# A change to a kernel

A Trainium2 kernel in Tile for eight cores. Each change is traced through the code before it is run; then its result is given, and at the end why.

## The inputs

From the reference program:

~~~python
D_MODEL = 1024
BATCH = 1
SEQ = 1024
DEPTH = 1
N_META = 16
BLOCK = 128
META_PAD = BLOCK - N_META
RET_HEADS = 4
RET_DK = D_MODEL // 8
RET_DV = D_MODEL // 4
DIFF_HEADS = 8
DIFF_HD = D_MODEL // 16
DIFF_VD = 2 * DIFF_HD
CONV_WIDTH = D_MODEL
CONV_K = 3
N_BRANCH = 3
BRANCH_W = D_MODEL
D_FF = 4 * D_MODEL
EPS = 1e-6
NEG_INF = -1e30
IN_WIDTHS = (RET_HEADS * RET_DK, RET_HEADS * RET_DK, RET_HEADS * RET_DV, RET_HEADS * RET_DV,
             2 * DIFF_HEADS * DIFF_HD, 2 * DIFF_HEADS * DIFF_HD, DIFF_HEADS * DIFF_VD,
             CONV_WIDTH, CONV_WIDTH, CONV_WIDTH, N_BRANCH * D_MODEL)
D_IN = sum(IN_WIDTHS)
kernel_name = "hybrid_retention_diffattn_shortconv_block"
_drawn_inputs = setup_float32
def setup_float32(seed: int = 0) -> dict:
    key = jax.random.key(0)
    ks = jax.random.split(key, 13)
    nrm = jax.random.normal
    f32 = jnp.float32
    return {
        "x": nrm(ks[0], (BATCH, SEQ, D_MODEL), f32),
        "meta_tokens": nrm(ks[1], (N_META, D_MODEL), f32),
        "norm1_w": 1.0 + 0.02 * nrm(ks[2], (DEPTH, D_MODEL), f32),
        "w_in": nrm(ks[3], (DEPTH, D_MODEL, D_IN), f32) * D_MODEL ** -0.5,
        "conv_w": nrm(ks[4], (DEPTH, CONV_K, CONV_WIDTH), f32) * CONV_K ** -0.5,
        "diff_lambda": 0.1 * nrm(ks[5], (DEPTH, 4, DIFF_HD), f32),
        "diff_subln_w": 1.0 + 0.02 * nrm(ks[6], (DEPTH, DIFF_VD), f32),
        "w_branch": nrm(ks[7], (DEPTH, N_BRANCH, BRANCH_W, D_MODEL), f32) * BRANCH_W ** -0.5,
        "w_out": nrm(ks[8], (DEPTH, D_MODEL, D_MODEL), f32) * D_MODEL ** -0.5,
        "norm2_w": 1.0 + 0.02 * nrm(ks[9], (DEPTH, D_MODEL), f32),
        "w_up": nrm(ks[10], (DEPTH, D_MODEL, D_FF), f32) * D_MODEL ** -0.5,
        "w_down": nrm(ks[11], (DEPTH, D_FF, D_MODEL), f32) * D_FF ** -0.5,
        "final_norm_w": 1.0 + 0.02 * nrm(ks[12], (D_MODEL,), f32),
    }
def setup_float32(seed=0):
    import zlib
    import numpy as np
    out = dict(_drawn_inputs(seed))
    spreads = {}
    factors = {'diff_subln_w': 7.148, 'norm2_w': 3.545, 'final_norm_w': 2.875}
    for name, (base, spread) in spreads.items():
        noise = np.random.default_rng([zlib.crc32(name.encode()), seed]).standard_normal(out[name].shape)
        drawn = base * np.exp(spread * noise) if base else spread * noise
        out[name] = __import__('jax').numpy.asarray(drawn.astype(out[name].dtype))
    for name, factor in factors.items():
        out[name] = (out[name] * factor).astype(out[name].dtype)
    return out
def setup_inputs():
    return {k: jnp.asarray(v).astype(jnp.bfloat16) for k, v in setup_float32(0).items()}
~~~

## The kernel

This version passes the check below.

~~~python
import contextlib
import numpy as np
import ml_dtypes
import concourse.bass as bass
import concourse.tile as tile
from concourse import mybir
from concourse.libnrt import ArmIdentity, get_dma_mask_from_physical
BF = mybir.dt.bfloat16
F32 = mybir.dt.float32
ACT = mybir.ActivationFunctionType
ALU = mybir.AluOpType
AX = mybir.AxisListType
T = 1040
NM = 16
EPS = 1e-6
NB = 8
GRP = [list(range(8))]
def input_shard_spec():
    return {"conv_w": (None, None, ("core_a", "core_b", "hbm"))}
def _chip_peers():
    arms = [ArmIdentity(k, n=512) for k in range(512)]
    at = {(a.node_id_4, a.logical): a.pa for a in arms}
    return {int(a): [at[a.node_id_4, a.logical - a.logical % 8 + r] for r in range(8)] for a in arms}
def _consts():
    bf = ml_dtypes.bfloat16
    sq = np.zeros((128, 256), np.float32)
    sq[:, 0:128] = np.eye(128)
    q = np.arange(128)
    sq[:, 128:256] = np.where(q[:, None] >= q[None, :], 0.0, -1e30)
    pos = np.arange(T, dtype=np.float64)
    kaug = np.zeros((8, 2, T), np.float64)
    for h in range(8):
        slope = 2.0 ** (-(h + 1))
        kaug[h, 0] = slope * 32 * (pos // 32)
        kaug[h, 1] = slope * (pos % 32)
    ret = np.zeros((8, 128, 260), np.float32)
    i = np.arange(128, dtype=np.float64)
    for c in range(8):
        h = c // 2
        lg = np.log1p(-np.exp2(-5.0 - h))
        d = i[None, :] - i[:, None]
        ks = 128.0 ** -0.5
        ret[c, :, 0:128] = np.where(d >= 0, ks * np.exp(lg * np.maximum(d, 0)), 0.0)
        ret[c, :, 128:256] = np.exp(lg * (i + 1.0))[None, :]
        ret[c, :, 256] = ks * np.exp(lg * (127.0 - i))
        ret[c, :, 257] = np.exp(lg * 128.0)
        ret[c, 0:16, 258] = ks * np.exp(lg * (127.0 - np.arange(112, 128)))
    return sq.astype(bf), kaug.astype(bf), ret
def kernel(tc, ins, outs):
    nc = tc.nc
    out = outs[0]
    x = ins["x"]
    w_in = ins["w_in"]
    sq_np, kaug_np, ret_np = _consts()
    sq_d = nc.inline_tensor(sq_np, name="c_sq")
    kaug_d = nc.inline_tensor(kaug_np, name="c_kaug")
    ret_d = nc.inline_tensor(ret_np, name="c_ret")
    peers = _chip_peers()
    with tc.tile_pool(name="cst", bufs=1) as cst, \
         tc.tile_pool(name="xch", bufs=1) as xch, \
         tc.tile_pool(name="wst2", bufs=1) as wst2, \
         contextlib.ExitStack() as ctx:
        sq = cst.tile([128, 256], BF, name="sq")
        ident = sq[:, 0:128]
        mbias = sq[:, 128:256]
        rows = cst.tile([32, 128], BF, name="rows")
        colw = cst.tile([128, 32], F32, name="colw")
        rsl = cst.tile([128, 4], F32, name="rsl")
        gate = cst.tile([128, 1], BF, name="gate")
        mhalf = cst.tile([128, 1], F32, name="mhalf")
        ones = cst.tile([128, 128], BF, name="ones")
        gin = xch.tile([128, 8, 3, 128], BF, name="gin")
        din = xch.tile([128, 8, 128], BF, name="din")
        cin = xch.tile([128, 8, 128], BF, name="cin")
        rin = xch.tile([128, 8, 2, 128], BF, name="rin")
        qk = xch.tile([128, 2, T], BF, name="qk")
        def big():
            return wst2.tile([128, 8, 1024], BF, name="big", tag="big", bufs=6)
        nc.gpsimd.memset(mhalf[:], -0.5)
        nc.gpsimd.memset(ones[:], 1.0 / 256)
        def rstd_of(pool, ms, p, tag):
            r = pool.tile([128, 1], F32, name=tag, tag=tag, bufs=4)
            nc.gpsimd.tensor_tensor(r[0:p], ms, mhalf[0:p, 0:1], ALU.pow)
            return r
        with tc.tile_pool(name="sB", bufs=1, side="right") as sB, \
             tc.tile_pool(name="ps", bufs=1, space=bass.MemoryType.PSUM) as ps, \
             tc.collective(replica_groups=GRP, shared_outs=[gin[:], din[:], cin[:], rin[:], qk[:]], sems=5) as cc:
            sem_g, sem_d, sem_c, sem_r, sem_x = cc.sems
            poolA = tc.tile_pool(name="sA", bufs=1, side="left")
            s1 = poolA.__enter__()
            def proj_ps():
                return ps.tile([128, 512], F32, name="pj", tag="pj", bufs=2)
            def tr_ps(tag="trp"):
                return ps.tile([128, 1024], BF, name="trp", tag=tag, bufs=2)
            def xtile(name):
                return s1.tile([128, T], BF, name=name, tag="xt", bufs=4)
            def xtileB(name):
                return sB.tile([128, T], BF, name=name, tag="xtb", bufs=4)
            nc.scalar.dma_start(out=sq[:], in_=sq_d[:, :])
            xs = [s1.tile([128, 2, T], BF, name="xs", tag="S", bufs=2) for i in range(2)]
            xt = [xtile("xt")] + [xs[i // 2][:, i % 2, :] for i in range(4)] + [xtileB("xt") for t in range(4)]
            for t in (1, 2, 0, 3, 4):
                src = ins["meta_tokens"][:, :] if t == 0 else x[0, (t - 1) * 128:t * 128, :]
                nc.sync.dma_start(out=xt[t][0:(NM if t == 0 else 128), 0:1024], in_=src)
            nc.scalar.dma_start(out=rows[0:8, :], in_=ins["norm1_w"][0, :].rearrange("(k p) -> k p", p=128))
            nc.gpsimd.dma_start(out=rows[8:16, :], in_=ins["norm2_w"][0, :].rearrange("(k p) -> k p", p=128))
            nc.gpsimd.dma_start(out=rows[16:19, :], in_=ins["conv_w"][0, :, :])
            nc.gpsimd.dma_start(out=rows[19:20, :], in_=ins["diff_subln_w"][:, :])
            pid = nc.sync.partition_id()
            off = pid * 128
            hoff = (pid // 2) * 128
            wv = w_in[0].rearrange("(k p) n -> p k n", p=128)
            def wtile(pool, tag, bufs, *cols):
                w = pool.tile([128, 8, sum(c[2] for c in cols)], BF, name="w", tag=tag, bufs=bufs)
                at = 0
                for o, b, sz in cols:
                    nc.sync.dma_start(out=w[:, :, at:at + sz], in_=wv[:, :, bass.ds(o + b, sz)])
                    at += sz
                return w
            kq = [s1.tile([128, T], BF, name=f"kq{m}") for m in range(2)]
            qq = [s1.tile([128, 1024], BF, name=f"qq{m}") for m in range(2)]
            for m in range(2):
                nc.vector.memset(qq[m][64:66, :], 1.0)
            rc = s1.tile([128, 260], F32, name="rc")
            w_dq = wtile(s1, "A", 2, (off, 3072, 128))
            w_dk = wtile(s1, "A", 2, (off, 4096, 128))
            w_v = wtile(s1, "wv", 1, (off, 1024, 128), (off, 5120, 128))
            for t in range(5, 9):
                nc.sync.dma_start(out=xt[t][:, 0:1024], in_=x[0, (t - 1) * 128:t * 128, :])
            for m in range(2):
                nc.sync.dma_start(out=kq[m][64:66, :], in_=kaug_d[bass.ds(pid, 1), :, :].rearrange("a r t -> (a r) t"))
            lamt = s1.tile([128, 256], BF, name="lamt", tag="AT", bufs=2)
            nc.sync.dma_start(out=lamt[:], in_=ins["diff_lambda"][0].rearrange("a b -> (a b)").partition_broadcast(128))
            w_rx = wtile(sB, "wc", 2, (hoff + (pid % 2) * 512, 0, 128))
            nc.sync.dma_start(out=rc[:], in_=ret_d[bass.ds(pid, 1), :, :].rearrange("a p n -> (a p) n"))
            w_rg = wtile(sB, "wc", 2, (off, 2048, 128))
            wbr = {}
            def load_wbr(b):
                wbr[b] = big()
                nc.sync.dma_start(out=wbr[b][:], in_=ins["w_branch"][0, b].rearrange("(k p) n -> p k n", p=128))
            w_g = [wtile(sB, "xtb", 4, (pid * 384, 9216 + i * 128, 128)) for i in range(3)]
            w_cb = wtile(sB, "xtb", 4, (off, 6144, 128))
            load_wbr(1)
            load_wbr(0)
            w_cc = wtile(sB, "wc", 2, (off, 7168, 128))
            load_wbr(2)
            w_cx = wtile(sB, "wc", 2, (off, 8192, 128))
            wout = big()
            nc.sync.dma_start(out=wout[:], in_=ins["w_out"][0].rearrange("(k p) n -> p k n", p=128))
            wupv = ins["w_up"][0].rearrange("(k p) n -> p k n", p=128)
            wdnv = ins["w_down"][0].rearrange("(k p) n -> p k n", p=128)
            wup = [big(), big()]
            nc.sync.dma_start(out=wup[0][:], in_=wupv[:, :, 0:1024])
            nc.sync.dma_start(out=wup[1][:], in_=wupv[:, :, 1024:2048])
            META, H0, H1 = (0, NM), (NM, 512), (NM + 512, 512)
            def projT(w, chunks, evac, wo=0):
                for (c0, n) in chunks:
                    pt = proj_ps()
                    for k in range(8):
                        nc.tensor.matmul(pt[:, 0:n], lhsT=w[:, k, wo:wo + 128], rhs=hT[:, k, c0:c0 + n],
                                         start=(k == 0), stop=(k == 7))
                    with tc.high_priority():
                        after = evac(pt, c0, n)
                    if after:
                        after()
            def ev_dq(pt, c0, n):
                nc.scalar.mul(qq[0][0:64, c0 - NM:c0 - NM + n], pt[0:64, 0:n], 0.125)
                nc.scalar.mul(qq[1][0:64, c0 - NM:c0 - NM + n], pt[64:128, 0:n], 0.125)
            def ev_dk(pt, c0, n):
                nc.vector.tensor_copy(kq[0][0:64, c0:c0 + n], pt[0:64, 0:n])
                nc.vector.tensor_copy(kq[1][0:64, c0:c0 + n], pt[64:128, 0:n])
            V = s1.tile([128, 9, 256], BF, name="V")
            def projV(t, eng):
                p = NM if t == 0 else 128
                c0 = 0 if t == 0 else NM + (t - 1) * 128
                pt = proj_ps()
                for k in range(8):
                    nc.tensor.matmul(pt[0:p, 0:256], lhsT=hT[:, k, c0:c0 + p], rhs=w_v[:, k, :], start=(k == 0), stop=(k == 7))
                if eng is nc.scalar:
                    nc.scalar.copy(V[0:p, t, :], pt[0:p, 0:256])
                else:
                    nc.vector.tensor_copy(V[0:p, t, :], pt[0:p, 0:256])
            qdT, kd = xtile("qdT"), xtile("kd")
            qT, kT = qk[:, 0, NM:T], qk[:, 1, :]
            intraT = rc[:, 0:128]
            qdec = rc[:, 128:256]
            rx = xtile("rx")
            def ev_rx(pt, c0, n):
                nc.scalar.copy(rx[:, c0:c0 + n], pt[:, 0:n])
            def exchange_qk():
                for arm in tc.SwitchCoreId([mybir.EngineType.Pool], n=512):
                    rank = arm.logical % 8
                    for to in (rank, rank ^ 1):
                        dst, me = peers[int(arm)][to], peers[int(arm)][rank]
                        mask = get_dma_mask_from_physical(me.phys, dst.phys)
                        assert mask.bit_count() == 16
                        cc.remote_dma(qk[:, rank % 2, :], rx[:], remote_sem=sem_x, pid=dst.pnc, routing_id=dst.rid, dma_engine_mask=mask)
                cc.wait_inc(sem_x, 32, acquire=[qk[:]])
            hT = sB.tile([128, 8, T], BF, name="hT")
            n1 = [colw[:, k:k + 1] for k in range(8)]
            cw = [colw[:, 16 + k:17 + k] for k in range(3)]
            sub_w = colw[:, 19:20]
            trb = {}
            def square(t, eng):
                p = NM if t == 0 else 128
                junk = s1.tile([128, T], BF, name="junk", tag="P", bufs=4)
                ss = s1.tile([128, 1], F32, name="ss", tag="ss", bufs=5)
                if eng is nc.scalar:
                    nc.scalar.activation(junk[0:p, 0:1024], xt[t][0:p, 0:1024], ACT.Square, accum_out=ss[0:p])
                else:
                    nc.vector.scalar_tensor_tensor(junk[0:p, 0:1024], xt[t][0:p, 0:1024], 1.0, xt[t][0:p, 0:1024],
                                                   op0=ALU.mult, op1=ALU.mult, accum_out=ss[0:p])
                nc.gpsimd.tensor_scalar(ss[0:p], ss[0:p], 1.0 / 1024, EPS, op0=ALU.mult, op1=ALU.add)
                nc.gpsimd.tensor_tensor(ss[0:p], ss[0:p], mhalf[0:p, 0:1], ALU.pow)
                return ss
            def scale(t, rs):
                p = NM if t == 0 else 128
                nc.vector.tensor_scalar_mul(xt[t][0:p, 0:1024], xt[t][0:p, 0:1024], rs[0:p])
            def trans(t):
                i = (t - 1) % 4
                if i == 0:
                    for q in range(4):
                        trb[q] = tr_ps("trp" if q < 2 else "sp")
                for k in range(8):
                    o = (k % 2) * 512 + i * 128
                    nc.tensor.transpose(trb[k // 2][:, o:o + 128], xt[t][:, k * 128:(k + 1) * 128], ident)
            def trans_evac(c0, on_act):
                for k in (0, 2, 1, 3, 4, 6, 5, 7):
                    src = trb[k // 2][:, (k % 2) * 512:(k % 2) * 512 + 512]
                    if k // 2 in on_act:
                        nc.scalar.activation(hT[:, k, c0:c0 + 512], src, ACT.Copy, scale=n1[k])
                    else:
                        nc.vector.tensor_scalar_mul(hT[:, k, c0:c0 + 512], src, n1[k])
            with tc.manual_schedule(engines={mybir.EngineType.PE, mybir.EngineType.Activation, mybir.EngineType.DVE, mybir.EngineType.Pool}):
                warm = ps.tile([128, 512], F32, name="ov", tag="ov", bufs=2)
                for i in range(40):
                    nc.tensor.matmul(warm[:, 0:128], lhsT=ones[:], rhs=ones[:], start=True, stop=True)
                cps = proj_ps()
                nc.tensor.matmul(cps[:, 0:8], lhsT=rows[0:8, :], rhs=ident[0:8, 0:8], start=True, stop=True)
                r1 = square(1, nc.scalar)
                r2 = square(2, nc.vector)
                nc.vector.tensor_copy(colw[:, 0:8], cps[:, 0:8])
                r3 = square(3, nc.scalar)
                scale(1, r1)
                trans(1)
                scale(2, r2)
                trans(2)
                r4 = square(4, nc.scalar)
                scale(3, r3)
                trans(3)
                r0 = square(0, nc.scalar)
                scale(4, r4)
                trans(4)
                scale(0, r0)
                trans_evac(NM, (1, 3))
                projT(w_dq, [H0], ev_dq)
                r5 = square(5, nc.scalar)
                mps = tr_ps("ov")
                for k in range(8):
                    nc.tensor.transpose(mps[:, k * 128:k * 128 + NM], xt[0][0:NM, k * 128:(k + 1) * 128], ident[0:NM, 0:NM])
                nc.vector.tensor_mul(hT[:, :, 0:NM], mps[:].rearrange("p (k c) -> p k c", k=8)[:, :, 0:NM],
                                     colw[:, 0:8].unsqueeze(2).to_broadcast([128, 8, NM]))
                r6 = square(6, nc.scalar)
                projT(w_dk, [H0, META], ev_dk)
                r7 = square(7, nc.scalar)
                projV(1, nc.vector)
                scale(5, r5)
                projV(2, nc.vector)
                r8 = square(8, nc.vector)
                trans(5)
                projV(3, nc.scalar)
                scale(6, r6)
                trans(6)
                projV(4, nc.scalar)
                scale(7, r7)
                trans(7)
                projV(0, nc.scalar)
                scale(8, r8)
                trans(8)
                trans_evac(NM + 512, (1, 3))
            projT(w_dq, [H1], ev_dq)
            projT(w_dk, [H1], ev_dk)
            for t in range(5, 9):
                projV(t, nc.scalar)
            cps = tr_ps()
            nc.tensor.transpose(cps[:, 0:20], rows[0:20, :], ident[0:20, 0:20])
            nc.vector.tensor_copy(colw[:, 8:19], cps[:, 8:19])
            nc.vector.tensor_scalar_mul(colw[:, 19:20], cps[:, 19:20], 0.8)
            lamp = s1.tile([128, 2, 64], F32, name="lamp", tag="A", bufs=2)
            lams = s1.tile([128, 4], F32, name="lams")
            lt = lamt[:].rearrange("p (a b c) -> p a b c", a=2, b=2)
            nc.vector.tensor_mul(lamp[:], lt[:, :, 0, :], lt[:, :, 1, :])
            nc.vector.reduce_sum(lams[:, 0:2], lamp[:], axis=AX.X)
            nc.scalar.activation(lams[:, 0:2], lams[:, 0:2], ACT.Exp)
            nc.vector.tensor_sub(lams[:, 2:3], lams[:, 1:2], lams[:, 0:1])
            nc.vector.tensor_scalar_add(lams[:, 2:3], lams[:, 2:3], -0.2)
            nlam = lams[:, 2:3]
            dsend = s1.tile([128, 8, 128], BF, name="dsend", tag="xt", bufs=4)
            bnds = [0, 400, 912, 1040]
            def attn_gen(b):
                n = NM + 128 * (b + 1)
                P = []
                s1t = []
                for m in range(2):
                    S = s1.tile([128, T], F32, name="S", tag="S", bufs=2)
                    mx = s1.tile([128, 4], F32, name="mx", tag="mx", bufs=4)
                    nch = 0
                    for ci in range(3):
                        lo, hi = bnds[ci], min(bnds[ci + 1], n)
                        if lo >= n:
                            break
                        nch += 1
                        sp = ps.tile([128, 512], F32, name="sp", tag="sp", bufs=2)
                        last = hi == n
                        nc.tensor.matmul(sp[:, 0:hi - lo], lhsT=qq[m][0:66, b * 128:(b + 1) * 128], rhs=kq[m][0:66, lo:hi],
                                         start=True, stop=not last)
                        if last:
                            nc.tensor.matmul(sp[:, n - 128 - lo:n - lo], lhsT=ident, rhs=mbias, start=False, stop=True)
                        nc.vector.tensor_scalar(S[:, lo:hi], sp[:, 0:hi - lo], 1.0, -3.0e38, op0=ALU.mult, op1=ALU.max,
                                                accum_out=mx[:, ci:ci + 1])
                    nmx = s1.tile([128, 1], F32, name="nmx", tag="nmx", bufs=4)
                    nc.vector.tensor_reduce(nmx[:], mx[:, 0:nch], axis=AX.X, op=ALU.max, negate=True)
                    Pm = s1.tile([128, T], BF, name="P", tag="P", bufs=4)
                    sm = s1.tile([128, 1], F32, name="sm", tag="sm", bufs=6)
                    nc.scalar.activation(Pm[:, 0:n], S[:, 0:n], ACT.Exp, bias=nmx[:], accum_out=sm[:])
                    P.append(Pm)
                    s1t.append(sm)
                cf = s1.tile([128, 4], F32, name="cf", tag="cf", bufs=3)
                nc.vector.reciprocal(cf[:, 0:1], s1t[1][:])
                nc.vector.scalar_tensor_tensor(cf[:, 1:2], s1t[0][:], nlam, cf[:, 0:1], op0=ALU.mult, op1=ALU.mult)
                A = s1.tile([128, T], BF, name="A", tag="A", bufs=2)
                nc.vector.scalar_tensor_tensor(A[:, 0:n], P[1][:, 0:n], cf[:, 1:2], P[0][:, 0:n], op0=ALU.mult, op1=ALU.add)
                yield
                AT = s1.tile([128, 9, 128], BF, name="AT", tag="AT", bufs=2)
                pt = tr_ps()
                for kb in range(b + 1):
                    nc.tensor.transpose(pt[:, kb * 128:(kb + 1) * 128], A[:, NM + kb * 128:NM + (kb + 1) * 128], ident)
                ptm = tr_ps()
                nc.tensor.transpose(ptm[0:NM, 0:128], A[:, 0:NM], ident)
                nc.any.tensor_copy(AT[:, 0:b + 1, :].rearrange("p a c -> p (a c)"), pt[:, 0:(b + 1) * 128])
                nc.any.tensor_copy(AT[0:NM, 8, :], ptm[0:NM, 0:128])
                yield
                ov = ps.tile([128, 512], F32, name="ov", tag="ov", bufs=2)
                nc.tensor.matmul(ov[:, 0:128], lhsT=AT[0:NM, 8, :], rhs=V[0:NM, 0, 128:256], start=True, stop=False)
                for kb in range(b + 1):
                    nc.tensor.matmul(ov[:, 0:128], lhsT=AT[:, kb, :], rhs=V[:, kb + 1, 128:256], start=False, stop=kb == b)
                oj = s1.tile([128, 128], BF, name="oj", tag="oj", bufs=1)
                nc.scalar.activation(oj[:], ov[:, 0:128], ACT.Square, accum_out=cf[:, 2:3])
                nc.gpsimd.tensor_scalar(cf[:, 3:4], s1t[0][:], s1t[0][:], EPS, op0=ALU.mult, op1=ALU.mult)
                nc.gpsimd.tensor_scalar(cf[:, 2:3], cf[:, 2:3], 1.0 / 128, cf[:, 3:4], op0=ALU.mult, op1=ALU.add)
                rs = rstd_of(s1, cf[:, 2:3], 128, "rsd")
                on = s1.tile([128, 128], BF, name="on", tag="on", bufs=2)
                nc.scalar.activation(on[:], ov[:, 0:128], ACT.Copy, scale=rs[:])
                yield
                po = tr_ps()
                nc.tensor.transpose(po[:, 0:128], on[:], ident)
                nc.scalar.activation(dsend[:, b, :], po[:, 0:128], ACT.Copy, scale=sub_w)
            def attn_block(b):
                for _ in attn_gen(b):
                    pass
            rsend = s1.tile([128, 8, 2, 128], BF, name="rsend", tag="wv", bufs=1)
            state = [None]
            def kdec(t0, t1):
                pk = tr_ps()
                for t in range(t0, t1):
                    p = NM if t == 0 else 128
                    c0 = 0 if t == 0 else NM + (t - 1) * 128
                    nc.tensor.transpose(pk[0:p, (t - t0) * 128:(t - t0 + 1) * 128], kT[:, c0:c0 + p], ident)
                f0 = t0
                if t0 == 0:
                    nc.vector.tensor_scalar_mul(kd[0:NM, 0:128], pk[0:NM, 0:128], rc[0:NM, 258:259])
                    f0 = 1
                nc.vector.tensor_scalar_mul(kd[:, f0 * 128:t1 * 128], pk[:, (f0 - t0) * 128:(t1 - t0) * 128], rc[:, 256:257])
            def ret_chunk(c):
                pkv = NM if c == 0 else 128
                kv = ps.tile([128, 512], F32, name="ov", tag="ov", bufs=2)
                nc.tensor.matmul(kv[:, 0:128], lhsT=kd[0:pkv, c * 128:(c + 1) * 128], rhs=V[0:pkv, c, 0:128], start=True, stop=True)
                stn = s1.tile([128, 128], F32, name="st", tag="st", bufs=2)
                if c == 0:
                    nc.vector.tensor_copy(stn[:], kv[:, 0:128])
                else:
                    nc.vector.scalar_tensor_tensor(stn[:], state[0][:], rc[:, 257:258], kv[:, 0:128], op0=ALU.mult, op1=ALU.add)
                state[0] = stn
                sb = s1.tile([128, 128], BF, name="sb", tag="sb", bufs=2)
                nc.gpsimd.tensor_copy(sb[:], stn[:])
                sc = ps.tile([128, 512], F32, name="ov", tag="ov", bufs=2)
                nc.tensor.matmul(sc[:, 0:128], lhsT=kT[:, NM + c * 128:NM + (c + 1) * 128], rhs=qT[:, c * 128:(c + 1) * 128],
                                 start=True, stop=True)
                scm = s1.tile([128, 128], BF, name="scm", tag="scm", bufs=2)
                nc.vector.tensor_mul(scm[:], sc[:, 0:128], intraT)
                yp = ps.tile([128, 512], F32, name="ov", tag="ov", bufs=2)
                nc.tensor.matmul(yp[:, 0:128], lhsT=V[:, c + 1, 0:128], rhs=scm[:], start=True, stop=False)
                nc.tensor.matmul(yp[:, 0:128], lhsT=sb[:], rhs=qdT[:, c * 128:(c + 1) * 128], start=False, stop=True)
                nc.any.tensor_copy(rsend[:, c, 0, :], yp[:, 0:128])
            projT(w_rx, [META, H0, H1], ev_rx)
            exchange_qk()
            for b in range(2):
                attn_block(b)
            for h in range(2):
                nc.vector.tensor_mul(qdT[:, h * 512:(h + 1) * 512].rearrange("p (c i) -> p c i", i=128),
                                     qT[:, h * 512:(h + 1) * 512].rearrange("p (c i) -> p c i", i=128),
                                     qdec.unsqueeze(1).to_broadcast([128, 4, 128]))
            kdec(0, 8)
            attn_block(2)
            for c in range(0, 3):
                ret_chunk(c)
            def ev_rg(pt, c0, n):
                b0 = (c0 - NM) // 128
                th = sB.tile([128, 512], F32, name="th", tag="th", bufs=2)
                nc.scalar.activation(th[:, 0:n], pt[:, 0:n], ACT.Tanh, scale=0.5)
                nc.vector.scalar_tensor_tensor(rsend[:, b0:b0 + 4, 1, :], th[:, 0:n].rearrange("p (s f) -> p s f", s=4), 1.0,
                                               pt[:, 0:n].rearrange("p (s f) -> p s f", s=4), op0=ALU.add, op1=ALU.mult)
            projT(w_rg, [H0, H1], ev_rg)
            attn_block(3)
            for c in range(3, 6):
                ret_chunk(c)
            attn_block(4)
            for c in range(6, 8):
                ret_chunk(c)
            cc.remote_dma_broadcast_einops(rin[:].rearrange("p s a f -> p s (a f)"), rsend[:].rearrange("p s a f -> p s (a f)"),
                                           remote_sem=sem_r, rearrange="R p S f -> S p R f")
            attn_block(5)
            a6, a7 = attn_gen(6), attn_gen(7)
            next(a6)
            next(a7)
            cbs = xtile("cbs")
            def ev_cb(pt, c0, n):
                nc.scalar.copy(cbs[:, c0 - NM:c0 - NM + n], pt[:, 0:n])
            projT(w_cb, [H0, H1], ev_cb)
            u = xtileB("u")
            def ev_cc(pt, c0, n):
                nc.scalar.copy(u[:, c0:c0 + n], pt[:, 0:n])
            projT(w_cc, [META, H0, H1], ev_cc)
            def ev_cx(pt, c0, n):
                nc.vector.tensor_mul(u[:, c0:c0 + n], pt[:, 0:n], u[:, c0:c0 + n])
                if c0 < NM:
                    return
                def chain():
                    o = slice(c0 - NM, c0 - NM + n)
                    yv = sB.tile([128, 512], BF, name="th", tag="th", bufs=2)
                    nc.vector.tensor_scalar_mul(yv[:], u[:, c0 - 2:c0 - 2 + n], cw[0])
                    nc.vector.scalar_tensor_tensor(yv[:], u[:, c0 - 1:c0 - 1 + n], cw[1], yv[:], op0=ALU.mult, op1=ALU.add)
                    nc.vector.scalar_tensor_tensor(yv[:], u[:, c0:c0 + n], cw[2], yv[:], op0=ALU.mult, op1=ALU.add)
                    nc.vector.tensor_mul(cbs[:, o], cbs[:, o], yv[:])
                return chain
            gsend = sB.tile([128, 8, 3, 128], BF, name="gsend")
            def gate_evac(gi):
                def ev_g(pt, c0, n):
                    th = sB.tile([128, 512], F32, name="th", tag="th", bufs=2)
                    nc.scalar.activation(th[:, 0:n], pt[:, 0:n], ACT.Tanh, scale=0.5)
                    b0 = (c0 - NM) // 128
                    nc.vector.tensor_scalar(gsend[:, b0:b0 + 4, gi, :], th[:].rearrange("p (s f) -> p s f", s=4), 0.5, 0.5,
                                            op0=ALU.mult, op1=ALU.add)
                return ev_g
            projT(w_g[0], [H0, H1], gate_evac(0))
            projT(w_cx, [META, H0, H1], ev_cx)
            with tc.manual_schedule(engines={mybir.EngineType.PE}):
                next(a6)
                next(a6)
                projT(w_g[1], [H0], gate_evac(1))
                next(a6, None)
                cc.wait_inc(sem_r, 16, acquire=[rin[:]])
                yc = qk[:, 0, 0:1024].rearrange("p (a f) -> p a f", a=8)
                ysq = qk[:, 1, 0:1024].rearrange("p (a f) -> p a f", a=8)
                rv = rin[:].rearrange("p (h e) a f -> p e a h f", e=2)
                ycv = yc.rearrange("p (h e) f -> p e h f", e=2)
                yqv = ysq.rearrange("p (h e) f -> p e h f", e=2)
                def v4(t):
                    return t[:].rearrange("p (h f) -> p h f", h=4)
                pm = ps.tile([128, 512], F32, name="pj", tag="pj", bufs=2)
                for e in range(2):
                    i_pm = nc.tensor.matmul(pm[:], lhsT=ones[:], rhs=rv[:, e, 0], start=(e == 0), stop=(e == 1))
                for e in range(2):
                    nc.vector.tensor_sub(ycv[:, e], rv[:, e, 0], v4(pm))
                    nc.scalar.activation(yqv[:, e], ycv[:, e], ACT.Square)
                next(a7)
                projT(w_g[1], [H1], gate_evac(1))
                pv = ps.tile([128, 512], F32, name="pj", tag="pj", bufs=2)
                for h in range(4):
                    for e in range(2):
                        i_pv = nc.tensor.matmul(pv[:, h:h + 1], lhsT=ysq[:, 2 * h + e, :], rhs=ones[:, 0:1], start=(e == 0), stop=(e == 1))
                projT(w_g[2], [H0], gate_evac(2))
                next(a7)
                nc.vector.tensor_scalar(rsl[:, 0:4], pv[:, 0:4], EPS, None, op0=ALU.add)
                nc.gpsimd.tensor_tensor(rsl[:, 0:4], rsl[:, 0:4], mhalf[:].to_broadcast([128, 4]), ALU.pow)
                dg = sB.tile([128, 4, 128], BF, name="th", tag="th", bufs=2)
                for h in range(4):
                    nc.vector.tensor_scalar_mul(dg[:, h, :], ident, rsl[:, h:h + 1])
                rb = ps.tile([128, 512], F32, name="pj", tag="pj", bufs=2)
                nc.tensor.matmul(rb[:], lhsT=ones[:], rhs=dg[:].rearrange("p h f -> p (h f)"), start=True, stop=True)
                for e in range(2):
                    nc.vector.scalar_tensor_tensor(ycv[:, e], ycv[:, e], 128.0, v4(rb), op0=ALU.mult, op1=ALU.mult)
                    nc.vector.tensor_mul(rv[:, e, 0], ycv[:, e], rv[:, e, 1])
                projT(w_g[2], [H1], gate_evac(2))
                next(a7, None)
            csend = cbs[:, 0:1024].rearrange("p (s f) -> p s f", s=8)
            cc.remote_dma_broadcast_einops(cin[:], csend, remote_sem=sem_c, rearrange="R p S f -> S p R f")
            cc.remote_dma_broadcast_einops(din[:], dsend[:], remote_sem=sem_d, rearrange="R p S f -> S p R f")
            cc.remote_dma_broadcast_einops(gin[:].rearrange("p s a f -> p s (a f)"), gsend[:].rearrange("p s a f -> p s (a f)"),
                                           remote_sem=sem_g, rearrange="R p S f -> S p R f")
            nc.gpsimd.tensor_copy(gate[:], gsend[:, 7, 2, 127:128])
            poolA.__exit__(None, None, None)
            s2w = ctx.enter_context(tc.tile_pool(name="s2w", bufs=1, side="left", reuse_waits="tile"))
            late = [s2w.tile([128, 8, 1024], BF, name=f"late{i}") for i in range(3)]
            wup += late[0:2]
            for i in range(3):
                nc.gpsimd.tensor_copy(late[i][:, 0, 0:1], gate[:])
            cc.wait_inc(sem_c, 16, acquire=[cin[:]])
            cc.wait_inc(sem_g, 16, acquire=[gin[:]])
            cc.wait_inc(sem_d, 16, acquire=[din[:]])
        with tc.tile_pool(name="s2", bufs=1, side="right", reuse_waits="tile") as s2, \
             tc.tile_pool(name="ps2", bufs=1, space=bass.MemoryType.PSUM, reuse_waits="tile") as ps2:
            SP_ORDER = tc.manual_schedule(engines={mybir.EngineType.SP})
            SP_ORDER.__enter__()
            xr = s2.tile([128, 1024], BF, name="xr")
            fnw = s2.tile([128, 1024], BF, name="fnw")
            for t in (xr, fnw):
                nc.gpsimd.tensor_copy(t[:, 0:1], gate[:])
            nc.sync.dma_start(out=xr[:], in_=x[0, bass.ds(off, 128), :])
            nc.sync.dma_start(out=fnw[:], in_=ins["final_norm_w"][:].partition_broadcast(128))
            nc.sync.dma_start(out=late[0][:], in_=wupv[:, :, 2048:3072])
            nc.sync.dma_start(out=late[1][:], in_=wupv[:, :, 3072:4096])
            nc.sync.dma_start(out=late[2][:], in_=wdnv[:, 0:8, :])
            wdn = late[2:]
            for i in range(1, 4):
                w = big()
                nc.sync.dma_start(out=w[:], in_=wdnv[:, i * 8:(i + 1) * 8, :])
                wdn.append(w)
            SP_ORDER.__exit__(None, None, None)
            def pb():
                return ps2.tile([128, 512], F32, name="pb", tag="pb", bufs=4)
            ginf = gin[:].rearrange("p s a f -> p (s a f)")
            acc = s2.tile([128, 1024], F32, name="acc")
            mT = s2.tile([128, 8, 128], BF, name="mT")
            mTf = mT[:].rearrange("p k f -> p (k f)")
            def branch(bi, b, act):
                for jh in range(2):
                    pt = pb()
                    for jj in range(4):
                        j = jh * 4 + jj
                        for k in range(8):
                            nc.tensor.matmul(pt[:, jj * 128:(jj + 1) * 128], lhsT=wbr[b][:, k, j * 128:(j + 1) * 128],
                                             rhs=act[:, k, :], start=(k == 0), stop=(k == 7))
                    sl = slice(jh * 512, (jh + 1) * 512)
                    g = ginf[:, b * 1024 + jh * 512:b * 1024 + (jh + 1) * 512]
                    if bi == 0:
                        nc.vector.tensor_mul(acc[:, sl], pt[:], g)
                    else:
                        tm = s2.tile([128, 512], F32, name="tm", tag="tm", bufs=2)
                        nc.vector.tensor_mul(tm[:], pt[:], g)
                        nc.vector.tensor_add((mTf if bi == 2 else acc)[:, sl], tm[:], acc[:, sl])
            branch(0, 2, cin)
            branch(1, 0, rin[:, :, 0])
            branch(2, 1, din)
            x1 = s2.tile([128, 1024], F32, name="x1")
            h2 = s2.tile([128, 1024], BF, name="h2", tag="h2")
            h2T = s2.tile([128, 8, 128], BF, name="h2T")
            sst = s2.tile([128, 12], F32, name="sst")
            jk = s2.tile([128, 512], BF, name="jk", tag="jk", bufs=2)
            for j in range(2):
                sl = slice(j * 512, (j + 1) * 512)
                pt = pb()
                for k in range(8):
                    nc.tensor.matmul(pt[:], lhsT=mT[:, k, :], rhs=wout[:, k, sl], start=(k == 0), stop=(k == 7))
                nc.vector.tensor_add(h2[:, sl], pt[:], xr[:, sl])
                nc.vector.tensor_add(x1[:, sl], pt[:], xr[:, sl])
                pt2 = ps2.tile([128, 1024], BF, name="pt2", tag="pt2", bufs=1)
                for k in range(4):
                    nc.tensor.transpose(pt2[:, k * 128:(k + 1) * 128], h2[:, j * 512 + k * 128:j * 512 + (k + 1) * 128], ident)
                for k in range(4):
                    kk = j * 4 + k
                    if k % 2 == 0:
                        nc.vector.tensor_scalar_mul(h2T[:, kk, :], pt2[:, k * 128:(k + 1) * 128], colw[:, 8 + kk:9 + kk])
                    else:
                        nc.scalar.activation(h2T[:, kk, :], pt2[:, k * 128:(k + 1) * 128], ACT.Copy, scale=colw[:, 8 + kk:9 + kk])
            for j in range(2):
                nc.scalar.activation(jk[:], x1[:, j * 512:(j + 1) * 512], ACT.Square, accum_out=sst[:, j:j + 1])
            nc.vector.tensor_add(sst[:, 2:3], sst[:, 0:1], sst[:, 1:2])
            nc.vector.tensor_scalar(sst[:, 2:3], sst[:, 2:3], 1.0 / 1024, EPS, op0=ALU.mult, op1=ALU.add)
            nc.vector.reciprocal(sst[:, 3:4], sst[:, 2:3])
            uT = s2.tile([128, 32, 128], BF, name="uT")
            for f4 in range(8):
                pt = pb()
                for fi in range(4):
                    f = f4 * 4 + fi
                    for k in range(8):
                        nc.tensor.matmul(pt[:, fi * 128:(fi + 1) * 128], lhsT=wup[f // 8][:, k, (f % 8) * 128:(f % 8 + 1) * 128],
                                         rhs=h2T[:, k, :], start=(k == 0), stop=(k == 7))
                rl = s2.tile([128, 512], F32, name="rl", tag="rl", bufs=2)
                nc.scalar.activation(rl[:], pt[:], ACT.Relu)
                nc.vector.tensor_mul(uT[:, f4 * 4:(f4 + 1) * 4, :].rearrange("p a c -> p (a c)"), rl[:], rl[:])
            x2 = s2.tile([128, 1024], F32, name="x2")
            parts = [(0, 512), (512, 256), (768, 256)]
            pd = [ps2.tile([128, 512], F32, name=f"pd{i}") for i in range(3)]
            def down(pi, f):
                c0, n = parts[pi]
                nc.tensor.matmul(pd[pi][:, 0:n], lhsT=uT[:, f, :], rhs=wdn[f // 8][:, f % 8, c0:c0 + n], start=(f == 0), stop=(f == 31))
            for f in range(24):
                for pi in range(3):
                    down(pi, f)
            for pi, (c0, n) in enumerate(parts):
                for f in range(24, 32):
                    down(pi, f)
                nc.vector.scalar_tensor_tensor(x2[:, c0:c0 + n], pd[pi][:, 0:n], sst[:, 3:4], x1[:, c0:c0 + n], op0=ALU.mult, op1=ALU.add)
                jk = s2.tile([128, 512], BF, name="jk", tag="jk", bufs=2)
                nc.scalar.activation(jk[:, 0:n], x2[:, c0:c0 + n], ACT.Square, accum_out=sst[:, 4 + pi:5 + pi])
            nc.vector.tensor_scalar(sst[:, 7:8], sst[:, 4:5], sst[:, 5:6], EPS * 1024, op0=ALU.add, op1=ALU.add)
            nc.vector.tensor_scalar(sst[:, 8:9], sst[:, 7:8], sst[:, 6:7], 1.0 / 1024, op0=ALU.add, op1=ALU.mult)
            rs3 = rstd_of(s2, sst[:, 8:9], 128, "rs3")
            fo = s2.tile([128, 4, 256], BF, name="fo")
            ev = wst2.tile([128, 4, 8, 256], BF, name="ev", tag="big", bufs=6)
            outv = out[0].rearrange("(r p) (c f) -> p c r f", p=128, c=4)
            for c in range(4):
                nc.vector.scalar_tensor_tensor(fo[:, c, :], x2[:, c * 256:(c + 1) * 256], rs3[:], fnw[:, c * 256:(c + 1) * 256],
                                               op0=ALU.mult, op1=ALU.mult)
            with tc.collective(replica_groups=GRP, shared_outs=[ev[:]], sems=4) as c2:
                for arm in tc.SwitchCoreId([mybir.EngineType.Pool], n=512):
                    rank = arm.logical % 8
                    dst = peers[int(arm)][0]
                    masks = [get_dma_mask_from_physical(p.phys, dst.phys) for p in peers[int(arm)]]
                    for c in range(4 if rank else 0):
                        c2.remote_dma(ev[:, c, rank, :], fo[:, c, :], remote_sem=c2.sems[c], pid=dst.pnc, routing_id=dst.rid,
                                      dma_engine_mask=masks[rank])
                    if rank == 0:
                        c2.wait_entry_barrier(synchronizes=[ev[:]])
                        for c in range(4):
                            c2.wait_inc(c2.sems[c], sum(m.bit_count() for m in masks[1:]), acquire=[ev[:, c]])
            with tc.If(pid == 0):
                nc.sync.dma_start(out=out[0, 0:128, :], in_=fo[:].rearrange("p c f -> p (c f)"))
                for c in range(4):
                    nc.sync.dma_start(out=outv[:, c, 1:8], in_=ev[:, c, 1:8])
~~~

## The check

Each version is built for the chip and then run in the instruction-level simulator with its race detector on. The run must end, and the outputs must be finite and agree with the reference within bounds. A version can fail by a data race, a semaphore race, a deadlock, NaN or inf, wrong values, a read of memory that it has not written, or a refusal by the build. The simulator fills memory that was never written with NaN and refuses most reads of bytes that still belong to an earlier tile. Tile gives a tile its slot at its first write; tiles of one tag take their slots in the order in which the code first writes them, while other ready work may be reordered; a deadlock over slots is found when the kernel is built.

## Change 1, to the kernel above

~~~diff
--- before.py
+++ after.py
@@ -530,7 +530,7 @@
             def pb():
                 return ps2.tile([128, 512], F32, name="pb", tag="pb", bufs=4)
             ginf = gin[:].rearrange("p s a f -> p (s a f)")
-            acc = s2.tile([128, 1024], F32, name="acc")
+            acc = s2.tile([128, 1024], F32, name="acc", tag="acc", bufs=1)
             mT = s2.tile([128, 8, 128], BF, name="mT")
             mTf = mT[:].rearrange("p k f -> p (k f)")
             def branch(bi, b, act):
@@ -557,41 +557,69 @@
             h2T = s2.tile([128, 8, 128], BF, name="h2T")
             sst = s2.tile([128, 12], F32, name="sst")
             jk = s2.tile([128, 512], BF, name="jk", tag="jk", bufs=2)
+            po = [ps2.tile([128, 512], F32, name="pd", tag=f"pd{j}", bufs=1) for j in range(2)]
+            th2 = [ps2.tile([128, 4, 128], BF, name="th2", tag=t, bufs=1) for t in ("pt2", "pd2")]
+            def out_mm(j, ks):
+                for k in ks:
+                    nc.tensor.matmul(po[j][:], lhsT=mT[:, k, :], rhs=wout[:, k, j * 512:(j + 1) * 512], start=(k == 0), stop=(k == 7))
+            def h2_piece(q):
+                j = q // 2
+                sl = slice(q * 256, (q + 1) * 256)
+                nc.vector.tensor_add(h2[:, sl], po[j][:, (q % 2) * 256:(q % 2 + 1) * 256], xr[:, sl])
+                tp = th2[q % 2][:, j * 2:j * 2 + 2, :]
+                for k in range(2):
+                    nc.tensor.transpose(tp[:, k, :], h2[:, (q * 2 + k) * 128:(q * 2 + k + 1) * 128], ident)
+                if q % 2:
+                    nc.vector.tensor_mul(h2T[:, q * 2:q * 2 + 2, :], tp, colw[:, 8 + q * 2:10 + q * 2].unsqueeze(2).to_broadcast([128, 2, 128]))
+                else:
+                    for k in range(2):
+                        kk = q * 2 + k
+                        nc.scalar.activation(h2T[:, kk, :], tp[:, k, :], ACT.Copy, scale=colw[:, 8 + kk:9 + kk])
+            uT = s2.tile([128, 32, 128], BF, name="uT")
+            up_ps = [None] * 8
+            def up_mm(f4, ks):
+                if up_ps[f4] is None:
+                    up_ps[f4] = pb()
+                pt = up_ps[f4]
+                for k in ks:
+                    for fi in range(4):
+                        f = f4 * 4 + fi
+                        nc.tensor.matmul(pt[:, fi * 128:(fi + 1) * 128], lhsT=wup[f // 8][:, k, (f % 8) * 128:(f % 8 + 1) * 128],
+                                         rhs=h2T[:, k, :], start=(k == 0 and fi == 0), stop=(k == 7 and fi == 3))
+            def up_act(f4):
+                rl = s2.tile([128, 512], F32, name="rl", tag="rl", bufs=2)
+                nc.scalar.activation(rl[:], up_ps[f4][:], ACT.Relu)
+                nc.vector.tensor_mul(uT[:, f4 * 4:(f4 + 1) * 4, :].rearrange("p a c -> p (a c)"), rl[:], rl[:])
+            out_mm(0, range(4))
+            out_mm(1, range(2))
+            out_mm(0, range(4, 8))
+            h2_piece(0)
+            out_mm(1, range(2, 8))
+            h2_piece(1)
+            for f4 in range(4):
+                up_mm(f4, range(0, 2))
+            h2_piece(2)
+            for f4 in range(4):
+                up_mm(f4, range(2, 4))
+            h2_piece(3)
             for j in range(2):
                 sl = slice(j * 512, (j + 1) * 512)
-                pt = pb()
-                for k in range(8):
-                    nc.tensor.matmul(pt[:], lhsT=mT[:, k, :], rhs=wout[:, k, sl], start=(k == 0), stop=(k == 7))
-                nc.vector.tensor_add(h2[:, sl], pt[:], xr[:, sl])
-                nc.vector.tensor_add(x1[:, sl], pt[:], xr[:, sl])
-                pt2 = ps2.tile([128, 1024], BF, name="pt2", tag="pt2", bufs=1)
-                for k in range(4):
-                    nc.tensor.transpose(pt2[:, k * 128:(k + 1) * 128], h2[:, j * 512 + k * 128:j * 512 + (k + 1) * 128], ident)
-                for k in range(4):
-                    kk = j * 4 + k
-                    if k % 2 == 0:
-                        nc.vector.tensor_scalar_mul(h2T[:, kk, :], pt2[:, k * 128:(k + 1) * 128], colw[:, 8 + kk:9 + kk])
-                    else:
-                        nc.scalar.activation(h2T[:, kk, :], pt2[:, k * 128:(k + 1) * 128], ACT.Copy, scale=colw[:, 8 + kk:9 + kk])
+                nc.vector.tensor_add(x1[:, sl], po[j][:], xr[:, sl])
             for j in range(2):
                 nc.scalar.activation(jk[:], x1[:, j * 512:(j + 1) * 512], ACT.Square, accum_out=sst[:, j:j + 1])
             nc.vector.tensor_add(sst[:, 2:3], sst[:, 0:1], sst[:, 1:2])
             nc.vector.tensor_scalar(sst[:, 2:3], sst[:, 2:3], 1.0 / 1024, EPS, op0=ALU.mult, op1=ALU.add)
             nc.vector.reciprocal(sst[:, 3:4], sst[:, 2:3])
-            uT = s2.tile([128, 32, 128], BF, name="uT")
-            for f4 in range(8):
-                pt = pb()
-                for fi in range(4):
-                    f = f4 * 4 + fi
-                    for k in range(8):
-                        nc.tensor.matmul(pt[:, fi * 128:(fi + 1) * 128], lhsT=wup[f // 8][:, k, (f % 8) * 128:(f % 8 + 1) * 128],
-                                         rhs=h2T[:, k, :], start=(k == 0), stop=(k == 7))
-                rl = s2.tile([128, 512], F32, name="rl", tag="rl", bufs=2)
-                nc.scalar.activation(rl[:], pt[:], ACT.Relu)
-                nc.vector.tensor_mul(uT[:, f4 * 4:(f4 + 1) * 4, :].rearrange("p a c -> p (a c)"), rl[:], rl[:])
+            for f4 in range(4):
+                up_mm(f4, range(4, 8))
+                up_act(f4)
+            for f4 in range(4, 8):
+                up_mm(f4, range(8))
+                up_act(f4)
             x2 = s2.tile([128, 1024], F32, name="x2")
-            parts = [(0, 512), (512, 256), (768, 256)]
-            pd = [ps2.tile([128, 512], F32, name=f"pd{i}") for i in range(3)]
+            xf = s2.tile([128, 1024], F32, name="xf", tag="acc", bufs=1)
+            parts = [(0, 512), (512, 384), (896, 128)]
+            pd = [ps2.tile([128, 512], F32, name="pd", tag=f"pd{i}", bufs=1) for i in range(3)]
             def down(pi, f):
                 c0, n = parts[pi]
                 nc.tensor.matmul(pd[pi][:, 0:n], lhsT=uT[:, f, :], rhs=wdn[f // 8][:, f % 8, c0:c0 + n], start=(f == 0), stop=(f == 31))
@@ -604,15 +632,21 @@
                 nc.vector.scalar_tensor_tensor(x2[:, c0:c0 + n], pd[pi][:, 0:n], sst[:, 3:4], x1[:, c0:c0 + n], op0=ALU.mult, op1=ALU.add)
                 jk = s2.tile([128, 512], BF, name="jk", tag="jk", bufs=2)
                 nc.scalar.activation(jk[:, 0:n], x2[:, c0:c0 + n], ACT.Square, accum_out=sst[:, 4 + pi:5 + pi])
-            nc.vector.tensor_scalar(sst[:, 7:8], sst[:, 4:5], sst[:, 5:6], EPS * 1024, op0=ALU.add, op1=ALU.add)
-            nc.vector.tensor_scalar(sst[:, 8:9], sst[:, 7:8], sst[:, 6:7], 1.0 / 1024, op0=ALU.add, op1=ALU.mult)
-            rs3 = rstd_of(s2, sst[:, 8:9], 128, "rs3")
+                nc.vector.scalar_tensor_tensor(xf[:, c0:c0 + n], x2[:, c0:c0 + n], 32.0, fnw[:, c0:c0 + n], op0=ALU.mult, op1=ALU.mult)
+                if pi == 1:
+                    nc.vector.tensor_scalar(sst[:, 7:8], sst[:, 4:5], sst[:, 5:6], EPS * 1024, op0=ALU.add, op1=ALU.add)
+            rs3 = sst[:, 8:9]
+            nc.gpsimd.tensor_scalar(rs3, sst[:, 6:7], sst[:, 7:8], None, op0=ALU.add)
+            nc.gpsimd.tensor_tensor(rs3, rs3, mhalf[:, 0:1], ALU.pow)
             fo = s2.tile([128, 4, 256], BF, name="fo")
             ev = wst2.tile([128, 4, 8, 256], BF, name="ev", tag="big", bufs=6)
             outv = out[0].rearrange("(r p) (c f) -> p c r f", p=128, c=4)
             for c in range(4):
-                nc.vector.scalar_tensor_tensor(fo[:, c, :], x2[:, c * 256:(c + 1) * 256], rs3[:], fnw[:, c * 256:(c + 1) * 256],
-                                               op0=ALU.mult, op1=ALU.mult)
+                sl = slice(c * 256, (c + 1) * 256)
+                if c % 2:
+                    nc.scalar.activation(fo[:, c, :], xf[:, sl], ACT.Copy, scale=rs3)
+                else:
+                    nc.vector.tensor_scalar_mul(fo[:, c, :], xf[:, sl], rs3)
             with tc.collective(replica_groups=GRP, shared_outs=[ev[:]], sems=4) as c2:
                 for arm in tc.SwitchCoreId([mybir.EngineType.Pool], n=512):
                     rank = arm.logical % 8
~~~

### Trace

**Step 1. The hunks in order.**
- Hunk 1: `acc` gets the explicit tag "acc" with bufs=1 (SBUF, 4 KiB per partition).
- Hunk 2a: `po[0..1]` take PSUM tags pd0 and pd1. `th2[0..1]` take tags pt2 and pd2, [128,4,128] BF, 1 KiB each.
- Hunk 2b: the output projection is split into `out_mm`, and the residual add, transpose and norm2 scaling into four `h2_piece` calls.
- Hunk 2c: the up projection becomes `up_mm`/`up_act`, k-outer, with a single start per bank. `uT` is declared earlier and the x1 adds come later.
- Hunk 2d: `xf` shares tag "acc". `parts` becomes 512/384/128, and `pd` takes tags pd0..pd2.
- Hunk 3: xf = x2·32·fnw. Sst column 7 is computed at pi==1, and column 8 is computed and raised to a power on GpSimd. `fo` is split between ScalarE and VectorE.

**Step 2. PSUM space.** Tag pb has 4 banks, and pd0, pd1, pd2 and pt2 have one each. That is 8 banks of 2 KiB, the whole of PSUM. `th2[1]` is smaller than `pd[2]`, but both are padded to one bank. No ninth bank appears.

**Step 3. Slots of tags used twice.** Could a bufs=1 tag lock up?
- pd0: `po[0]` is first written by `out_mm(0, range(4))` and last read by `x1[:, sl] = po[0] + xr`. `pd[0]` is first written by `down(0, 0)`, which is later and needs `uT`. The x1 add needs only po[0] and xr, so nothing in it waits on `pd[0]`.
- pd1: the same holds with j=1.
- pd2: `th2[1]` is last read by the `tensor_mul` of `h2_piece(3)`. `down(2, 0)` follows, and its `uT` already depends on h2T blocks 6 and 7.
- pt2 has one tile only.
- pb: the branches use six tiles, each released by its VectorE multiply. `up_ps[0..3]` then fill all four slots. `up_ps[4]` is first written after `up_mm(0, range(4, 8))` and `up_act(0)`, whose Relu is the last reader of `up_ps[0]`. Tiles 5, 6 and 7 wait likewise on 1, 2 and 3. No wait points backwards in program order.

**Step 4. The single start in `up_mm`.** `start=(k == 0 and fi == 0)` leaves fi=1..3 at k=0 without first_mm. Do they add onto old data? The Trainium skill's PSUM page says first_mm clears the written-bits of the whole 2 KiB bank on the quadrants written, and that a matmul without it overwrites where the bit is clear.
- Trip k=0, fi=0 (f4=0): clears bits of columns 0..511, writes 0..127 and sets their bits.
- fi=1: columns 128..255 have clear bits, so it overwrites. fi=2 and fi=3 do the same.
- k=1: all bits are set, so all four add.
- k=7, fi=3: last trip, the sole stop.

Every output has M=128, so all four quadrants are covered. Keeping the old per-fi start in a k-outer loop would have cleared the neighbours' bits; this form does not.

**Step 5. Order within that bank.** Could a fi=1 matmul run before the start? At k=0 all four read the same `h2T[:, 0, :]` and the same wup tile (f//8 is 0 for f4=0,1 and 1 for f4=2,3), and the start matmul is the tile's first write, which takes the slot. TensorE pairs in one bank keep queue order under Tile, and the tensor-engine page has matmuls start and complete in program order. No sibling becomes ready before the start.

**Step 6. Transposes between open groups.** `h2_piece(2)` transposes while up_ps[0..3] hold partial sums, and `h2_piece(0)` while po[1] is partial after k=0,1. A 2-byte transpose clears its own bank's bits. Those banks are pt2 and pd2, while the open groups are in pb banks and pd1. The partial sums keep their bits.

**Step 7. `h2_piece` indices.**
- q=0: po[0] columns 0..255, h2 0..255, th2[0] blocks 0 and 1. ScalarE writes h2T 0,1 with colw 8,9.
- q=1: po[0] 256..511, th2[1] blocks 0,1, h2T 2,3, colw 10:12.
- q=2: po[1] 0..255, th2[0] blocks 2,3, h2T 4,5, colw 12,13.
- q=3: po[1] 256..511, th2[1] blocks 2,3, h2T 6,7, colw 14:16.

Norm2's columns 8..15 are written by `nc.vector.tensor_copy(colw[:, 8:19], cps[:, 8:19])`. All eight h2T blocks are covered once, before `up_mm` reads them: 0,1, then 2,3, then 4..7.

**Step 8. Bank conflicts.** The transposes of q=2 write the bank that ScalarE read at q=0, in other columns. Same-bank pairs of two engines inside one tensor are serialized by Tile. VectorE reads po[0] while TensorE writes po[1], which is another bank. po[0] is complete through k=7 before `h2_piece(0)`, since `out_mm(0, range(4, 8))` precedes it.

**Step 9. Operand legality.** `tensor_add` takes po (PSUM) and xr (SBUF): one PSUM input. `tensor_mul` takes tp (PSUM, bf16, even 512-byte offsets) and a broadcast of colw, with shape [128,2,128] on both sides. Transposes write bf16 from bf16 with even runs. All start at partition 0, so the quadrants match. GpSimd touches only sst and mhalf, both in SBUF.

**Step 10. Output projection split.** For j=0, k runs 0..3 then 4..7; for j=1, 0..1 then 2..7. Starts fall at k=0 and stops at k=7. mT blocks 0..7 come from `branch(2, 1, din)`. The sum is unchanged.

**Step 11. The tail.** The parts cover 0..511, 512..895 and 896..1023, with no gap, each within one bank. At pi==1, sst4 and sst5 are both written, so sst7 = s0+s1+1024·EPS. GpSimd adds sst6 after the loop, giving S+1024·EPS, and the power −0.5 gives (mean+EPS)^−0.5 / 32. The factor 32.0 in `xf` restores it. The old `rs3[:]` uses become `rs3`, already an AP of [128,1]. `fo` block 3 reads xf 768..1023, filled by parts 1 and 2.

**Step 12. `xf` over `acc`.** acc's last read is the add into mTf in `branch(2, ...)`. xf's first write follows `down`, which depends on mT through h2T and uT. Each xf slice is written before fo reads it. SBUF does not grow: xf reuses acc and the rs3 tile is gone.

**Step 13. Big slots.** The wdn loads reuse the wbr slots, and ev takes one after wout. wout's last reader is `out_mm(1, range(2, 8))`, still far ahead of ev. The collective's lines are untouched.

**Step 14. Weighing.** No step ended in a fault. The riskiest new access is the start-less k=0 write of fi=1..3 in `up_mm`; it is closed by `start=(k == 0 and fi == 0)` clearing the whole bank first. Second is the reuse of pd0..pd2, closed by the x1 adds and `h2_piece(3)` standing before `down`. The remaining doubt is how the check treats one stop for four column ranges. The forecast is a pass.

Verdict before the run: it passes the check (chance of passing: 90 in 100).

### Result

The version passed the check.

## Why change 1 passed

A near version read memory that it had not written, or went out of bounds:

~~~text
concourse.bass_interp.WorkerFailure: Worker process crashed during simulation: 1 (exit code 1), 2 (exit code 1), 3 (exit code 1), 4 (exit code 1), 5 (exit code 1), 6 (exit code 1), 7 (exit code 1), 8 (exit code 1)
Worker 1 raised RuntimeError: Attempt to read data for sbuf tensor sst_2701 (id: 258) accessed memory that's potentially conflicting with
- hT_203 (line 199, id: 52)
(The other workers' errors are in this exception's `raised`, and on stderr.)
~~~

From that version to this one:

~~~diff
--- before.py
+++ after.py
@@ -635,5 +635,6 @@
                 nc.vector.scalar_tensor_tensor(xf[:, c0:c0 + n], x2[:, c0:c0 + n], 32.0, fnw[:, c0:c0 + n], op0=ALU.mult, op1=ALU.mult)
                 if pi == 1:
-                    rs3 = sst[:, 8:9]
+                    nc.vector.tensor_scalar(sst[:, 7:8], sst[:, 4:5], sst[:, 5:6], EPS * 1024, op0=ALU.add, op1=ALU.add)
+            rs3 = sst[:, 8:9]
             nc.gpsimd.tensor_scalar(rs3, sst[:, 6:7], sst[:, 7:8], None, op0=ALU.add)
             nc.gpsimd.tensor_tensor(rs3, rs3, mhalf[:, 0:1], ALU.pow)
~~~

The place closest to breaking is the final norm's scale. `nc.gpsimd.tensor_scalar(rs3, sst[:, 6:7], sst[:, 7:8], None, op0=ALU.add)` needs column 7, whose only writer is the line under `if pi == 1:`, `nc.vector.tensor_scalar(sst[:, 7:8], sst[:, 4:5], sst[:, 5:6], EPS * 1024, ...)`. It runs once, after columns 4 and 5 are filled. Column 6 comes at pi=2, and the factor 32.0 in `xf` cancels the sum's missing 1/1024.

The near version had only `rs3 = sst[:, 8:9]` under that `if`, so nothing wrote column 7. `sst` lies in `s2`, on the side that `sB` and its `hT` had used. The message says a read of `sst` met bytes of `hT`. It names no column, but column 7 is the one that the differing line fills. That most reads of bytes still owned by an earlier tile are refused is the check's stated rule. On a chip (not run) such bytes would silently scale the output.

The k-outer up projection holds by `start=(k == 0 and fi == 0)`. By the Trainium skill's PSUM page, one first_mm clears the written-bits of the whole 2 KiB bank on the quadrants written, and the later fi overwrite where bits are clear. A start per fi in that loop would have cleared the neighbours' bits, but only at k=0.

The trace in hindsight. The forecast was right. Step 11 decided it: it put the write of column 7 at pi=1, before the GpSimd add, though step 14 ranked the accumulation start as the riskiest access and left this read unnamed. Step 5's "No sibling becomes ready before the start" rests partly on the scheduler keeping the traced order of matmuls to disjoint columns, and step 13's "ev takes one after wout" guesses the slot. The pass shows that the built order gave right values; it does not show which slot `ev` took. It settles step 14's doubt: the builder and simulator accept one start and one stop for four column ranges.

To carry over. When a change spreads a norm's sum over several scratch columns of one tile, list each column's writer before its first reader, and check that a conditional write really runs and is not just a Python name being bound.
